# A change to a kernel

A Trainium2 kernel in Tile for eight cores. Each change is traced through the code before it is run; then its result is given, and at the end why.

## The inputs

From the reference program:

~~~python
D_MODEL = 1024
BATCH = 1
SEQ = 512
DEPTH = 2
N_GROUPS = 4
GROUP_WIDTH = D_MODEL // N_GROUPS
D_MIX = N_GROUPS * GROUP_WIDTH
HEAD_DIM = 64
N_HEADS_G = GROUP_WIDTH // HEAD_DIM
RWKV_LORA = 32
RWKV_DECAY_SCALE = math.exp(-0.5)
RWKV_LNX_EPS = 64e-5
RWKV_IN = 3 * GROUP_WIDTH + 2 * RWKV_LORA
RWKV_COLS = RWKV_IN + GROUP_WIDTH
BRANCH_COLS = 4 * GROUP_WIDTH
W_IN_COLS = RWKV_COLS + 3 * BRANCH_COLS
CONV_WIDTH = 3
MOBA_BLOCK = 256
MOBA_TOPK = 3
MOBA_QBLOCK = 128
RET_CHUNK = 128
REL_BUCKETS = 32
REL_MAX_DIST = 128
NORM_EPS = 1e-6
kernel_name = "hymba_style_rwkv7_conv_moba_retnet_hybrid"
_drawn_inputs = setup_float32
def setup_float32(seed: int = 0) -> dict:
    key = jax.random.key(0)
    ks = jax.random.split(key, 17)
    f32 = jnp.float32
    nrm = lambda k, shape: jax.random.normal(k, shape, f32)
    G, L = GROUP_WIDTH, RWKV_LORA
    return {
        "x": nrm(ks[0], (BATCH, SEQ, D_MODEL)),
        "norm_w": 1.0 + 0.02 * nrm(ks[1], (DEPTH, D_MODEL)),
        "w_in": nrm(ks[2], (DEPTH, D_MODEL, W_IN_COLS)) * D_MODEL ** -0.5,
        "w_out": nrm(ks[3], (DEPTH, D_MIX, D_MODEL)) * D_MIX ** -0.5,
        "rwkv_mu": jax.random.uniform(ks[4], (DEPTH, RWKV_IN), f32),
        "rwkv_w0": 0.5 * nrm(ks[5], (DEPTH, G)),
        "rwkv_w2": nrm(ks[6], (DEPTH, L, G)) * 0.5 * L ** -0.5,
        "rwkv_a0": 0.5 * nrm(ks[7], (DEPTH, G)),
        "rwkv_a2": nrm(ks[8], (DEPTH, L, G)) * 0.5 * L ** -0.5,
        "rwkv_k_k": 0.85 + 0.05 * nrm(ks[9], (DEPTH, G)),
        "rwkv_k_a": 1.0 + 0.05 * nrm(ks[10], (DEPTH, G)),
        "rwkv_r_k": 0.1 * nrm(ks[11], (DEPTH, N_HEADS_G, HEAD_DIM)),
        "rwkv_lnx_w": 1.0 + 0.02 * nrm(ks[12], (DEPTH, G)),
        "rwkv_lnx_b": 0.02 * nrm(ks[13], (DEPTH, G)),
        "conv_w": nrm(ks[14], (DEPTH, CONV_WIDTH, G)) * CONV_WIDTH ** -0.5,
        "rel_bias": 0.5 * nrm(ks[15], (REL_BUCKETS, N_HEADS_G)),
        "final_norm_w": 1.0 + 0.02 * nrm(ks[16], (D_MODEL,)),
    }
def setup_float32(seed=0):
    import zlib
    import numpy as np
    out = dict(_drawn_inputs(seed))
    spreads = {}
    factors = {'rwkv_k_k': 8.0,
     'rwkv_lnx_w': 6.953,
     'rwkv_lnx_b': 6.882,
     'final_norm_w': 8.165,
     'rel_bias': 3.522}
    for name, (base, spread) in spreads.items():
        noise = np.random.default_rng([zlib.crc32(name.encode()), seed]).standard_normal(out[name].shape)
        drawn = base * np.exp(spread * noise) if base else spread * noise
        out[name] = __import__('jax').numpy.asarray(drawn.astype(out[name].dtype))
    for name, factor in factors.items():
        out[name] = (out[name] * factor).astype(out[name].dtype)
    return out
def setup_inputs():
    return {k: jnp.asarray(v).astype(jnp.bfloat16) for k, v in setup_float32(0).items()}
~~~

## The kernel

This version passes the check below. Parts that the changes do not touch are left out, as marked.

~~~python
import math
import ml_dtypes
import numpy as np
import concourse.bass as bass
from concourse import mybir
bf = mybir.dt.bfloat16
f32 = mybir.dt.float32
ACT = mybir.ActivationFunctionType
OP = mybir.AluOpType
GROUPS = [list(range(8))]
T, D, L = 512, 1024, 2
C = 64
DECAY = math.exp(-0.5)
NEG = -1.0e30
NP_ = 14
(MU_R, MU_K, MU_V, MU_L, W0, A0, K_K, K_A, R_K, LNW, LNB, CW0, CW1, CW2) = range(NP_)
def input_shard_spec():
    hd = ("core_b", "hbm")
    return {
        "x": (None, ("core_a", "core_b", "hbm"), None),
        "rwkv_w0": (None, hd),
        "rwkv_w2": (None, None, hd),
# ... lines 23 to 32 left out
def _bucket(d):
    d = np.asarray(d)
    df = np.maximum(d, 1).astype(np.float32)
    large = 16 + (np.log(df / np.float32(16)) / np.float32(math.log(8.0)) * np.float32(16)).astype(np.int32)
    large = np.minimum(large, 31)
    return np.where(d < 16, d, large)
def _pack(parts, rows=128):
    offs, arrs, o = {}, [], 0
    for k, v in parts.items():
        offs[k] = (o, v.shape[1])
        arrs.append(v)
        o += v.shape[1]
    return offs, np.concatenate(arrs, 1).astype(ml_dtypes.bfloat16)
def _consts():
    eye = np.eye(128, dtype=np.float32)
    blk = np.zeros((128, 128), np.float32)
# ... lines 49 to 53 left out
    rw = {
# ... lines 55 to 58 left out
        "scanm": np.tile((np.arange(256) % 64 != 0).astype(np.float32), (128, 1)),
# ... lines 60 to 64 left out
    th = (1.0 / (10000.0 ** np.linspace(0.0, 1.0, 32, dtype=np.float32))).astype(np.float32)
# ... lines 66 to 68 left out
    at = {
        "flip": eye[::-1].copy(),
        "swp": swp,
        "cos": np.concatenate([np.ones((64, T)), cs], 0),
        "sin": np.concatenate([np.zeros((64, T)), sn], 0),
    }
# ... lines 75 to 82 left out
def _decay_tables():
    out = np.zeros((4, 128, T), np.float32)
    s = np.arange(128)[:, None]
    t = np.arange(T)[None, :]
    for h in range(4):
        lg = math.log(1.0 - 2.0 ** (-5.0 - h))
        out[h] = np.where(t >= s, np.exp(lg * np.maximum(t - s, 0)), 0.0)
    return out.reshape(512, T).astype(ml_dtypes.bfloat16)
def kernel(tc, ins, outs):
    nc = tc.nc
    V, S, G, PE = nc.vector, nc.scalar, nc.gpsimd, nc.tensor
    pid = nc.partition_id()
    (co, carr), (ro, rarr), (ao, aarr), oarr = _consts()
    NT = max(rarr.shape[1], aarr.shape[1])
# ... lines 97 to 110 left out
    SYNC = mybir.DependencyInfo(mybir.DependencyClass.Sync, mybir.DependencyReason.DATA)
    with contextlib.ExitStack() as es:
        pool = es.enter_context(tc.sbuf_pool(name="glob", bufs=1))
        dpool = es.enter_context(tc.tile_pool(name="dr", bufs=1, space=bass.MemoryType.DRAM))
        def sb(shape, dt, name):
            return pool.tile(shape, dt, name=name)
# ... lines 117 to 127 left out
        nws = [sb([128, 512], bf, f"nw{l}") for l in range(3)]
        def load_nw(l, eng):
            src = ins["norm_w"][l] if l < 2 else ins["final_norm_w"]
            src = src[0:D]
            src = bass.AP(tensor=src.tensor, offset=src.offset, ap=[[512, 2], [0, 64], [1, 512]])
            return [eng.dma_start(out=nws[l][:], in_=src)]
# ... lines 134 to 136 left out
        K = {k: cst[:, o:o + n] for k, (o, n) in co.items()}
# ... lines 138 to 140 left out
        held = []
        def load_w(l, slots, eng, hold=False):
            wv = ins["w_in"][l].rearrange("(k p) c -> p k c", p=128)
            for q in slots:
                rwo = (0, None, 256, 1088, 512, 1344, 832, 1600, 1856)[q]
                ato = (2112, 3136, 2368, 3392, 2624, 3648, 2880, 3904, 2112)[q]
                if q == 1:
                    base = isat * (ato - 768) + isat * h64 + 768
                else:
                    base = h64 + isat * (ato - rwo) + rwo
                i = eng.dma_start(out=wts[l][:, :, q, :], in_=wv[:, :, bass.ds(base, 64)])
                if hold:
                    held.append(i)
        def load_wo(l):
            wov = ins["w_out"][l].rearrange("(a e c p) n -> e a p c n", a=2, e=2, c=4, p=64)
            for e in range(2):
                for a in range(2):
                    held.append(nc.sync.dma_start(out=wos[l][64 * e:64 * e + 64, 4 * a:4 * a + 4, :], in_=wov[e, a]))
# ... lines 159 to 173 left out
        def late_params():
            for p, v in ((LNW, "rwkv_lnx_w"), (LNB, "rwkv_lnx_b")):
                held.append(nc.gpsimd.dma_start(out=prow[:, p, :], in_=ins[v][:, :]))
            held.append(nc.gpsimd.dma_start(out=prow[:, R_K, :], in_=ins["rwkv_r_k"][:, 0, :]))
            held.append(nc.gpsimd.dma_start(out=prow[:, CW0:CW0 + 3, :], in_=ins["conv_w"][:, :, :]))
            held.append(V.tensor_copy(lw[64:128, :, :], lw[0:64, :, :]))
        dect = sb([128, 512], bf, "dect")
        bv = sb([1, 640], bf, "bv")
        bdram = dpool.tile([1, 640], bf, name="bdram")
# ... lines 183 to 185 left out
        hwa = sb([128, 2, 2], f32, "hwa")
        hka = sb([128, 2, 2], f32, "hka")
        cdg = [sb([128, 3, 128], bf, f"cdg{l}") for l in range(L)]
        rblk = [sb([128, 128], bf, f"rblk{l}") for l in range(L)]
        psb0 = tc.psum_pool(name="psb0", bufs=1)
        psb = psb0.__enter__()
        NOSYNC = mybir.DependencyInfo(mybir.DependencyClass.NoSync, mybir.DependencyReason.DATA)
        def prm_cols(psum, lo, hi):
            pps = psum([128, hi - lo, 2], bf)
            for i in range(lo, hi):
                for th in range(2):
                    PE.transpose(pps[64 * th:64 * th + 64, i - lo, :], prow[:, i, :], K["eye"][0:2, 0:2])
            V.tensor_copy(prm[:, lo:hi, :], pps[:])
        def params(psum):
            prm_cols(psum, 0, A0 + 1)
            V.tensor_scalar(omu[:], prm[:, 0:4, :], -1.0, 1.0, OP.mult, OP.add)
            V.tensor_scalar(hwa[:], prm[:, W0:A0 + 1, :], 0.5, None, OP.mult)
        def params2(psum):
            prm_cols(psum, A0 + 1, NP_)
            V.tensor_scalar(hka[:, 0, :], prm[:, K_A, :], 0.5, None, OP.mult)
            V.tensor_scalar(hka[:, 1, :], prm[:, K_A, :], -0.5, 1.0, OP.mult, OP.add)
        def warm(psum, n, rhs=None, after=None):
            if rhs is None:
                rhs = last_pl[0][:].rearrange("p b t -> p (b t)")
            wps_ = psum([128, math.prod(rhs.shape[1:])])
            for i in range(n):
                for d in range(2):
                    m = PE.matmul(wps_[64 * d:64 * d + 64, :], lhsT=K["eye"][:, 64 * d:64 * d + 64], rhs=rhs, start=True, stop=True)
                    if after is not None and i + d == 0:
                        tc.add_manual_dep(m.ins, after.ins.name, NOSYNC, reason="filler behind this")
        last_pl = [None]
        def bias_table(psum):
            for i, (a, b) in enumerate(((0, 512), (512, 640))):
                bps = psum([1, 512])
                PE.matmul(bps[:, 0:b - a], lhsT=rb[:], rhs=oneh[:, a:b], start=True, stop=True)
                S.copy(bv[:, a:b], bps[:, 0:b - a])
            nc.gpsimd.dma_start(out=bdram[:], in_=bv[:])
            bsrc = bdram[0:1, 0:512]
            bsrc = bass.AP(tensor=bsrc.tensor, offset=bsrc.offset, ap=[[1, 128], [1, 512]])
            return nc.gpsimd.dma_start(out=btab[:], in_=bsrc)
        hTs = [[sb([128, 8, 4, 64], bf, f"hT{l}{d}") for d in range(2)] for l in range(L)]
# ... lines 227 to 232 left out
        mhalf = sb([128, 4], f32, "mhalf")
        V.memset(mhalf[:], -0.5)
        QRI = sb([128, 4, 3, 64], bf, "QRI")
        ysq = sb([128, 4, 65], f32, "ysq")
        HPZ = sb([128, 4, 2, 64], f32, "HPZ")
        halo = sb([128, 4], f32, "halo")
        Pt = sb([128, 4, 65], f32, "Pt")
        rsb = sb([128, 512], f32, "rsb")
        qsc = sb([128, 2], f32, "qsc")
        def init_consts():
            V.memset(ysq[:, :, 64:65], 64e-5)
            V.memset(Pt[:, :, 0:1], 1.0)
            V.memset(halo[0:64, :], 0.0)
            V.memset(rsb[0:64, :], 1.0)
            V.memset(qsc[0:64, 0:1], 0.125)
            V.memset(qsc[64:128, 0:1], 1.0)
            V.memset(qsc[0:64, 1:2], 1.0)
            V.memset(qsc[64:128, 1:2], 0.125)
        def rstd(xh, name, psb, split=False):
            ss = [pool.tile([128, 1], f32, name=f"ss{name}{h}") for h in range(2)]
            nps = psb.tile([128, 1], f32, name="nps", tag="p0")
            for h in range(2):
                junk = pool.tile([128, 256], bf, name=f"junk{h}", tag=f"junk{h}")
# ... lines 256 to 260 left out
            warm(lambda sh: psb.tile(sh, f32, name='wm', tag='p2'), 5, K["eye"].unsqueeze(1).broadcast_to([128, 2, 128]), m)
            rst = pool.tile([128, 1], f32, name=f"rst{name}")
            ms = pool.tile([128, 1], f32, name=f"ms{name}")
# ... lines 264 to 266 left out
        def boundary(xh, nw, name, psb, cc, sems, hT, split=False):
            xnw = [pool.tile([128, 256], bf, name=f"xnw{h}", tag=f"xnw{h}") for h in range(2)]
            if not split:
                V.tensor_tensor(xnw[0][:], xh[0], nw[:, 0:256], OP.mult)
            rst, mi, pw = rstd(xh, name, psb, split)
            if split:
                V.tensor_tensor(xnw[0][:], xh[0], nw[:, 0:256], OP.mult)
            x1 = V.tensor_tensor(xnw[1][:], xh[1], nw[:, 256:512], OP.mult)
            if not split:
                tc.add_manual_dep(x1.ins, mi.ins.name, NOSYNC, reason="the mean square goes first")
            rdg = pool.tile([128, 128], bf, name="rdg", tag="rdg")
            V.tensor_scalar(rdg[:], K["eye"], rst[:], None, OP.mult)
            tps = psb.tile([128, 4, 2, 64], f32, name="tps", tag="p1b")
            for b in range(4):
                m2 = PE.matmul(tps[:, b].rearrange("p d t -> p (d t)"), lhsT=xnw[b // 2][:, 128 * (b % 2):128 * (b % 2) + 128], rhs=rdg[:], start=True, stop=True)
            pls = []
            for d in range(2):
                pl = pool.tile([128, 4, 64], bf, name=f"pl{d}{name}")
                c = (S.copy if d == 0 else V.tensor_copy)(pl[:], tps[:, :, d, :])
                pls.append((pl, c))
            for d in range(2):
                cc.remote_dma_broadcast_einops(
                    hT[d][:].rearrange("p r k t -> p r (k t)"), pls[d][0][:].rearrange("p b t -> p (b t)"),
                    remote_sem=sems[d], repeat="R p f -> S p R f")
            for d in range(2):
                cc.wait_inc(sems[d], 16, acquire=[hT[d][:]])
            last_pl[0] = pls[0][0]
            if not split:
                warm(lambda sh: psb.tile(sh, f32, name="wm", tag="p2"), 8, xs[:, 0:256], m2)
            return pls[1][1], pls[0][1], m2, pw
        def rwkv(l, open_exchange):
            hT = hTs[l]
            wt = wts[l]
            def hx(k, th):
                return hT[k // 4][:, 4 * th:4 * th + 4, k % 4, :]
            def P(i):
                return prm[:, i, l:l + 1]
            with contextlib.ExitStack() as e2:
                wp = e2.enter_context(tc.sbuf_pool(name=f"rw{l}", bufs=1))
                pp = e2.enter_context(tc.psum_pool(name=f"rp{l}", bufs=1))
                def w(name, shape=(128, 256), dt=bf):
                    return wp.tile(list(shape), dt, name=f"{name}_{l}")
                cnt = [0, 0]
                def ps(shape, dt=f32):
                    cnt[0] += 1
                    return pp.tile(shape, dt, name=f"ps{cnt[0]}_{l}", tag=f"b{cnt[0] % ring[0]}")
                ring = [6]
                def side(shape, dt=f32):
                    cnt[1] += 1
                    return pp.tile(shape, dt, name=f"sd{cnt[1]}_{l}", tag=f"s{cnt[1] % 2}")
                TH = (slice(0, 64), slice(64, 128))
                def proj(wfn, half, p):
                    for k in range(4 * half, 4 * half + 4):
                        for th in range(2):
                            PE.matmul(p[TH[th]], lhsT=wfn(k), rhs=hx(k, th), start=k == 0, stop=k == 7)
                def side_half(q, half, p):
                    proj(lambda k: wt[:, k, q, :], half, p)
                def mix(p, mi, out):
                    t1 = wp.tile([128, 256], f32, name=f"mx{mi}_{l}")
                    S.activation(t1[:], p[:], ACT.Copy, scale=omu[:, mi, l:l + 1])
                    V.tensor_copy(halo[64:128, mi:mi + 1], p[0:64, 255:256])
                    V.scalar_tensor_tensor(out[:, 1:256], p[:, 0:255], P(mi), t1[:, 1:256], OP.mult, OP.add)
                    V.scalar_tensor_tensor(out[:, 0:1], halo[:, mi:mi + 1], P(mi), t1[:, 0:1], OP.mult, OP.add)
                def v3(t):
                    return t[:].rearrange("p (c t) -> p c t", c=4)
                def dmm(out, lh, rh, start=True, stop=True, cs_=range(4)):
                    for c in cs_:
                        for th in range(2):
                            PE.matmul(out(TH[th], c), lhsT=lh(TH[th], c), rhs=rh(TH[th], c), start=start, stop=stop)
                mask4 = K["mask"].rearrange("p (a t) -> p a t", a=2).unsqueeze(1).broadcast_to([128, 4, 2, 64])
                maskl4 = K["maskl"].unsqueeze(1).broadcast_to([128, 4, 64])
                eye4 = K["eye64"].unsqueeze(1).broadcast_to([128, 4, 64])
                ey = K["eye"]
                if l == 0:
                    G.tensor_copy(QRI[:, :, 2, :], eye4)
                    G.memset(HPZ[:], 0.0)
                warm(ps, 13 if l == 0 else 6)
                man = tc.manual_schedule(engines={mybir.EngineType.PE, mybir.EngineType.Activation, mybir.EngineType.DVE, mybir.EngineType.Pool})
                man.__enter__()
                wfs = [lambda k: wt[:, k, 1, :], lambda k: wt[:, k, 2, :], lambda k: wt[:, k, 0, :], lambda k: wt[:, k, 4, :]]
                lo, pk, pr, pv = [ps([128, 256]) for _ in range(4)]
                for f, p in zip(wfs, (lo, pk, pr, pv)):
                    proj(f, 0, p)
                for f, p in zip(wfs, (lo, pk, pr, pv)):
                    proj(f, 1, p)
                if l == 0:
                    params(ps)
                    warm(ps, 4)
                lm, km, rm, vm = w("lm"), w("km"), w("rm"), w("vm")
                mix(lo, MU_L, lm)
                mix(pk, MU_K, km)
                lt = w("lt")
                i = S.activation(lt[:], lm[:], ACT.Tanh)
                if l == 0:
                    late_loads(i)
                if l == 0:
                    params2(side)
                wps = ps([128, 256])
                aps = ps([128, 256])
                for th in range(2):
                    PE.matmul(wps[TH[th], :], lhsT=lw[64 * th:64 * th + 32, l, :], rhs=lt[64 * th:64 * th + 32, :], start=True, stop=True,
                              tile_position=(64 * th, 64 * th))
                for th in range(2):
                    PE.matmul(aps[TH[th], :], lhsT=lw[64 * th + 32:64 * th + 64, l, :], rhs=lm[64 * th + 32:64 * th + 64, :], start=True, stop=True,
                              tile_position=(64 * th + 32, 64 * th))
                mix(pr, MU_R, rm)
                sq = w("sq")
                S.activation(sq[:], km[:], ACT.Square, scale=P(K_K))
                pbc = side([128, 2, 256])
                pgh = side([128, 2, 256])
                pb, pc, pg, ph = pbc[:, 0], pbc[:, 1], pgh[:, 0], pgh[:, 1]
                side_half(3, 0, pb)
                nps = ps([128, 4])
                for c in range(4):
                    for th in range(2):
                        PE.matmul(nps[TH[th], c:c + 1], lhsT=sq[TH[th], 64 * c:64 * c + 64], rhs=K["blk"][TH[th], 64 * th:64 * th + 1], start=True, stop=True)
                ssb = w("ssb", (128, 4), f32)
                V.tensor_scalar(ssb[:], nps[:], 1e-24, None, OP.max)
                rin = w("rin", (128, 4))
                G.tensor_tensor(rin[:], ssb[:], mhalf[:], OP.pow)
                tw = w("tw", dt=f32)
                S.activation(tw[:], wps[:], ACT.Tanh, bias=hwa[:, 0, l:l + 1], scale=0.5)
                side_half(3, 1, pb)
                side_half(5, 0, pc)
                side_half(5, 1, pc)
                sg = w("sg", dt=f32)
                V.tensor_scalar(sg[:], tw[:], 1.0, None, OP.add)
                cs = w("cs", dt=f32)
                V.tensor_tensor_scan(cs[:], K["scanm"], sg[:], 0.0, OP.mult, OP.add)
                cs3 = cs[:].rearrange("p (c t) -> p c t", c=4)
                ta = w("ta")
                S.activation(ta[:], aps[:], ACT.Tanh, bias=hwa[:, 1, l:l + 1], scale=0.5)
                ff = w("ff")
                S.activation(ff[:], ta[:], ACT.Identity, bias=hka[:, 1, l:l + 1], scale=hka[:, 0, l:l + 1])
                pinv = w("pinv", (128, 4, 64), f32)
                S.activation(pinv[:], cs3, ACT.Exp, scale=0.5 * DECAY)
                S.activation(Pt[:, :, 1:65], cs3, ACT.Exp, scale=-0.5 * DECAY)
                kp = w("kp")
                G.tensor_tensor(kp[:], km[:], ff[:], OP.mult)
                Kt = w("Kt", (128, 4, 64))
                G.tensor_tensor(Kt[:], v3(kp), pinv[:], OP.mult)
                G.tensor_tensor(QRI[:, :, 1, :], v3(rm), Pt[:, :, 1:65], OP.mult)
                v1, v2 = w("v1", dt=f32), w("v2", (128, 257), f32)
                G.memset(v2[0:64, 0:1], 0.0)
                S.activation(v2[:, 1:257], pv[:], ACT.Copy, scale=P(MU_V))
                S.activation(v1[:], pv[:], ACT.Copy, scale=omu[:, MU_V, l:l + 1])
                G.tensor_copy(v2[64:128, 0:1], v2[0:64, 256:257])
                G.tensor_tensor(vm[:], v1[:], v2[:, 0:256], OP.add)
                ab = w("ab")
                V.scalar_tensor_tensor(v3(ab), v3(ta), 1.0, pinv[:], OP.add, OP.mult)
                rinv = ps([128, 256])
                for c in range(4):
                    for th in range(2):
                        PE.matmul(rinv[TH[th], 64 * c:64 * c + 64], lhsT=rin[TH[th], c:c + 1].broadcast_to([64, 64]), rhs=ey[TH[th], 64 * th:64 * th + 64], start=True, stop=True)
                kkn = w("kkn")
                V.scalar_tensor_tensor(kkn[:], km[:], P(K_K), rinv[:], OP.mult, OP.mult)
                nB = w("nB", (128, 4, 64))
                V.scalar_tensor_tensor(nB[:], v3(ab), -0.5, v3(kkn), OP.mult, OP.mult)
                V.tensor_tensor(QRI[:, :, 0, :], v3(kkn), Pt[:, :, 0:64], OP.mult)
                pbs, tcg, pcs, c3 = w("pbs"), w("tcg"), w("pcs"), w("c3")
                tg, pgc = w("tg"), w("pgc")
                cc_ = w("cc", (128, 258))
                cu = w("cu", (128, 258))
                side_half(6, 0, pg)
                side_half(6, 1, pg)
                side_half(7, 0, ph)
                S.copy(pbs[:], pb)
                S.copy(cc_[:, 2:258], pc)
                S.activation(tg[:], pg, ACT.Tanh, scale=0.5)
                n1p = ps([128, 4, 64])
                dmm(lambda s, c: n1p[s, c], lambda s, c: QRI[s, c, 0, :], lambda s, c: nB[s, c])
                N1 = w("N1", (128, 4, 64))
                V.tensor_tensor(N1[:], n1p[:], maskl4, OP.mult)
                MK = w("MK", (128, 4, 2, 64))
                kps = ps([128, 4, 2, 64])
                dmm(lambda s, c: kps[s, c], lambda s, c: Kt[s, c], lambda s, c: QRI[s, c, 0:2, :])
                V.tensor_tensor(MK[:], kps[:], mask4, OP.mult)
                tq = ps([128, 4, 64], bf)
                for c in range(4):
                    for th in range(2):
                        PE.transpose(tq[TH[th], c, :], QRI[TH[th], c, 0, :], ey[TH[th], 64 * th:64 * th + 64])
                X0 = w("X0", (128, 4, 2, 64))
                S.copy(X0[:, :, 0, :], tq[:])
                ntp = ps([128, 4, 64], bf)
                for c in range(4):
                    for th in range(2):
                        PE.transpose(ntp[TH[th], c, :], N1[TH[th], c, :], ey[TH[th], 64 * th:64 * th + 64])
                NT = w("NT", (128, 4, 64))
                S.copy(NT[:], ntp[:])
                Vt = w("Vt", (128, 4, 64))
                tv = ps([128, 4, 64])
                vm3 = v3(vm)
                for c in range(4):
                    for th in range(2):
                        PE.matmul(tv[TH[th], c, :], lhsT=vm3[TH[th], c, :], rhs=K["vcen"][TH[th], :], start=True, stop=True)
                S.copy(Vt[:], tv[:])
                Ktok = w("Ktok", (128, 4, 64))
                MB = w("MB", (128, 4, 2, 64))
                def tok_major(dst, src):
                    t_ = ps([128, 4, 64], bf)
                    for c in range(4):
                        for th in range(2):
                            PE.transpose(t_[TH[th], c, :], src[TH[th], c, :], ey[TH[th], 64 * th:64 * th + 64])
                    S.copy(dst, t_[:])
                def arb():
                    ab_ = ps([128, 4, 64])
                    dmm(lambda s, c: ab_[s, c], lambda s, c: nB[s, c], lambda s, c: QRI[s, c, 1, :])
                    V.tensor_tensor(MB[:, :, 0, :], ab_[:], mask4[:, :, 1, :], OP.mult)
                xprev = [X0[:, 0:2]]
                xa = lambda s, c: X0[s, c]
                def square(lev, Pn, PT_):
                    q1 = ps([128, 4, 64])
                    dmm(lambda s, c: q1[s, c], lambda s, c: Pn[s, c, :], lambda s, c: PT_[s, c, :])
                    P1 = w(f"P1{lev}", (128, 4, 64))
                    V.tensor_copy(P1[:], q1[:])
                    P0 = None
                    if lev < 4:
                        q0 = ps([128, 4, 64])
                        dmm(lambda s, c: q0[s, c], lambda s, c: PT_[s, c, :], lambda s, c: Pn[s, c, :])
                        P0 = w(f"P0{lev}", (128, 4, 64))
                        S.copy(P0[:], q0[:])
                    return P0, P1
                def apply(lev, xacc, PT_):
                    xpa, xpb = ps([128, 2, 2, 64]), ps([128, 2, 2, 64])
                    na, nb = w(f"Xa{lev}", (128, 2, 2, 64)), w(f"Xb{lev}", (128, 2, 2, 64))
                    for c in range(4):
                        for th in range(2):
# ... lines 494 to 496 left out
                            if c >= 2:
                                PE.matmul(o, lhsT=ey[s, 64 * th:64 * th + 64], rhs=xacc(s, c), start=False, stop=True)
                    V.tensor_tensor(na[:], xpa[:], xprev[0], OP.add)
                    S.copy(nb[:], xpb[:])
                    xprev[0] = na[:]
                    return lambda s, c: (na, nb)[c // 2][s, c % 2]
                Pn, PT_ = N1, NT
                Pq = square(0, Pn, PT_)
                av = ps([128, 4, 64])
                dmm(lambda s, c: av[s, c], lambda s, c: MK[s, c, 0, :], lambda s, c: Vt[s, c, :])
                S.copy(X0[:, :, 1, :], av[:])
                side_half(7, 1, ph)
                rk, gs = w("rk"), w("gs")
                gl, bg, bon = w("gl"), w("bg"), w("bon")
                G.tensor_tensor(rk[:], rm[:], kp[:], OP.mult)
                pcg_, bov = None, None
                for lev in range(5):
                    nxt = square(lev + 1, *Pq) if lev < 4 else None
                    xa = apply(lev, xa, PT_)
                    PT_ = Pq[1]
                    Pq = nxt
                    if lev == 0:
                        tok_major(Ktok[:], Kt)
                        tok_major(MB[:, :, 1, :], nB)
                        V.tensor_scalar(rblk[l][:], K["blk"], P(R_K), None, OP.mult)
                        S.copy(pgc[:], pg)
                    if lev == 1:
                        arb()
                        S.activation(tg[:], tg[:], ACT.Copy, bias=1.0)
                        S.copy(cu[:, 2:258], ph)
                        G.tensor_tensor(gs[:], tg[:], pgc[:], OP.mult)
                        G.tensor_scalar(gl[:], gs[:], P(LNW), 0.5, OP.mult, OP.mult)
                        G.tensor_tensor(cu[:, 2:258], cu[:, 2:258], cc_[:, 2:258], OP.mult)
                        G.memset(cu[0:64, 0:2], 0.0)
                        G.tensor_copy(cu[64:128, 0:2], cu[0:64, 256:258])
                    if lev >= 1 and lev < 4:
                        V.tensor_scalar(cdg[l][:, lev - 1, :], K["eye"], P(CW0 + lev - 1), None, OP.mult)
                    if lev == 4 and l == 0:
                        open_exchange()
                    if lev == 2:
                        pcg_ = side([128, 2, 256])
                        pcg, bo = pcg_[:, 0], pcg_[:, 1]
                        side_half(8, 0, pcg)
                    if lev == 3:
                        side_half(8, 1, pcg)
                        S.activation(tcg[:], pcg, ACT.Tanh, scale=0.5)
                xa = apply(5, xa, PT_)
                def ZW(s, c, a):
                    return xa(s, c)[:, a, :]
# ... lines 546 to 548 left out
                SG = w("SG", (128, 4, 2, 64))
                def gfmm(c):
                    for th in range(2):
                        s = TH[th]
                        o = (gfa, gfb)[c // 2][s, c % 2]
                        PE.matmul(o, lhsT=ZW(s, c, 0), rhs=MB[s, c, :, :], start=True, stop=c < 2)
                        if c >= 2:
                            PE.matmul(o, lhsT=ey[s, 64 * th:64 * th + 64], rhs=QRI[s, c, 1:3, :], start=False, stop=True)
# ... lines 557 to 569 left out
                def FG(s, c, a):
                    return (FGa, FGb)[c // 2][s, c % 2, a, :]
# ... lines 572 to 585 left out
                yT = pp.tile([128, 4, 64], f32, name=f"yT_{l}", tag="b4")
                yp = pp.tile([128, 4, 64], f32, name=f"yp_{l}", tag="b5")
                ring[0] = 4
                def yterm(n, th, c):
                    s = TH[th]
                    first = c == 0 and n == 0
                    last = n == (1 if th == 0 and c == 0 else 2)
                    a, b = ((lambda: (MK[s, c, 1, :], Vt[s, c, :])), (lambda: (MB[s, c, 0, :], ZW(s, c, 1))), (lambda: (FG(s, c, 0), Sx(th, c))))[n]()
                    PE.matmul(yp[s, c], lhsT=a, rhs=b, start=first, stop=last, skip_group_check=True)
                    PE.matmul(yT[s, c], lhsT=b, rhs=a, start=first, stop=last, skip_group_check=True)
                H1 = TH[1]
                S1 = w("S1", (128, 4, 64))
                def Sx(th, c):
                    return SG[TH[0], c, 0, :] if th == 0 else S1[TH[1], c, :]
# ... lines 600 to 620 left out
                GT = w("GT", (128, 3, 64))
# ... lines 622 to 650 left out
        def attn(l, open_exchange):
            hT = hTs[l]
            wt = wts[l]
            with contextlib.ExitStack() as e2:
                wp = e2.enter_context(tc.sbuf_pool(name=f"at{l}", bufs=1))
                pp = e2.enter_context(tc.psum_pool(name=f"ap{l}", bufs=1))
                def w(name, shape=(128, 512), dt=bf):
                    return wp.tile(list(shape), dt, name=f"{name}_{l}")
                cnt = [0]
                ring = [0]
                def ps(shape, dt=f32):
                    cnt[0] += 1
                    return pp.tile(shape, dt, name=f"as{cnt[0]}_{l}", tag=f"b{cnt[0] % 7}")
                U = slice(64, 128)
# ... lines 665 to 670 left out
                def proj_half(p, q, half):
                    for k in range(4 * half, 4 * half + 4):
                        PE.matmul(p[:], lhsT=wt[:, k, 2 * q:2 * q + 2, :].rearrange("p a b -> p (a b)"), rhs=hall(k), start=k == 0, stop=k == 7)
# ... lines 674 to 681 left out
                def rot_a(r, name):
                    sp = ps([128, 512])
                    PE.matmul(sp[U, :], lhsT=K["swp"][U, 64:128], rhs=r[U, :], start=True, stop=True)
                    t1, t2 = w(name + "1"), w(name + "2")
                    G.tensor_tensor(t1[U, :], r[U, :], K["cos"][U, :], OP.mult)
                    V.tensor_tensor(t2[U, :], sp[U, :], K["sin"][U, :], OP.mult)
                    return t1, t2
                def rot_b(t, name):
                    ro = w(name + "3")
                    V.tensor_tensor(ro[U, :], t[0][U, :], t[1][U, :], OP.add)
                    return ro
                pvt = ps([128, 4, 128])
                def vproj(tt):
                    for k in range(8):
                        for e in range(2):
                            PE.matmul(pvt[64 * e:64 * e + 64, tt, :], lhsT=hT[k // 4][:, 2 * tt + e, k % 4, :], rhs=wt[:, k, 4:6, :], start=k == 0, stop=k == 7)
                scs, mxs, exs, ens = {}, {}, {}, {}
                PT = w("PT", (128, 4, 512))
                def score(i):
                    n = 128 * (i + 1)
                    sc = ps([128, 512])
                    PE.matmul(sc[:, 0:n], lhsT=K["flip"], rhs=btab[:, 512 - n:512], start=True, stop=False)
                    PE.matmul(sc[:, 0:n], lhsT=qr[0:64, 128 * i:128 * i + 128], rhs=kr[0:64, 0:n], start=False, stop=True)
                    scs[i] = sc
                def soft(i):
                    n = 128 * (i + 1)
                    mx = w(f"mx{i}", (128, 1), f32)
                    V.tensor_reduce(mx[:], scs[i][:, 0:n], mybir.AxisListType.X, OP.max, negate=True)
                    ex = w(f"ex{i}", (128, n))
                    sm = w(f"sm{i}", (128, 1), f32)
                    S.activation(ex[:], scs[i][:, 0:n], ACT.Exp, bias=mx[:], accum_out=sm[:])
                    exs[i] = (ex, sm)
                def normp(i):
                    n = 128 * (i + 1)
                    ex, sm = exs[i]
                    rc = w(f"rc{i}", (128, 1), f32)
                    V.reciprocal(rc[:], sm[:])
                    en = w(f"en{i}", (128, n))
                    V.tensor_scalar(en[:], ex[:], rc[:], None, OP.mult)
                    ens[i] = en
                def trans(i):
                    tp = ps([128, 4, 128], bf)
                    for kb in range(i + 1):
                        PE.transpose(tp[:, kb, :], ens[i][:, 128 * kb:128 * kb + 128], K["eye"])
                    (V.tensor_copy if i % 2 == 0 else S.copy)(PT[:, 0:i + 1, 128 * i:128 * i + 128], tp[:, 0:i + 1, :])
# ... lines 727 to 740 left out
                RT = w("RT", (128, 4, 512))
# ... lines 742 to 754 left out
                po = pp.tile([128, 512], f32, name=f"po_{l}", tag="b7")
# ... lines 756 to 793 left out
        for p, v in ((K_K, "rwkv_k_k"), (K_A, "rwkv_k_a")):
            i = nc.gpsimd.dma_start(out=prow[:, p, :], in_=ins[v][:, :])
            tc.add_manual_dep(i.ins, pw.ins.name, NOSYNC, reason="behind the first norm")
        late_params()
        load_w(0, [3, 5], nc.sync, hold=True)
        held.append(nc.sync.dma_start(out=tcst[:, NT1:NT], in_=tdram[bass.ds(isat * 128, 128), NT1:NT]))
        load_w(0, [6, 7, 8], nc.sync, hold=True)
        held.append(nc.sync.dma_start(out=dect[:], in_=ddram[bass.ds((pid % 4) * 128, 128), :]))
        held.extend(load_nw(1, nc.sync))
        def late_loads(after):
            n = len(held)
            load_wo(0)
            load_w(1, [1, 2, 0, 4, 3, 5, 6, 7, 8], nc.sync, hold=True)
            held.extend(load_nw(2, nc.sync))
            load_wo(1)
            for i in held[n:]:
                tc.add_manual_dep(i.ins, after.ins.name, SYNC, reason="behind the loads of this layer")
        for i in held:
            tc.add_manual_dep(i.ins, plc.ins.name, SYNC, reason="after the first exchange starts")
        psb0.__exit__(None, None, None)
        plf = last_pl[0]
        def layers(mixer, cc):
# ... lines 816 to 818 left out
            def open_exchange():
                cc.remote_dma_broadcast_einops(first[:], warmup8[:], remote_sem=cc.sems[6], repeat="R p f -> S p R f")
                cc.wait_inc(cc.sems[6], 16, acquire=[first[:]])
            for l in range(L):
                mixer(l, open_exchange)
                yall = yalls[l]
                cc.remote_dma_broadcast_einops(yall[:], ymine[:], remote_sem=cc.sems[l], rearrange="R p (S t) -> S p R t")
                cc.wait_inc(cc.sems[l], 16, acquire=[yall[:]])
                psbc = tc.psum_pool(name=f"psb{l + 1}{an}", bufs=1)
                psb = psbc.__enter__()
                ops_ = [psb.tile([128, 256], f32, name=f"ops{h}", tag=("p1", "p3")[h]) for h in range(2)]
                for h in range(2):
                    for n, xa in enumerate(xadd):
                        for d in range(2):
                            PE.matmul(ops_[h][64 * d:64 * d + 64, :], lhsT=K["eye"][:, 64 * d:64 * d + 64], rhs=xa[h], start=n == 0, stop=False)
                for h in range(2):
                    for r in range(8):
# ... lines 836 to 838 left out
                warm(lambda sh: psb.tile(sh, f32, name="wm", tag="p2"), 2, xs[:, 0:256], m)
                xh = [o[:] for o in ops_]
                if l == 0:
                    boundary(xh, nws[1], f"1{an}", psb, cc, cc.sems[2:4], hTs[1])
                    his, los = [], []
                    for h in range(2):
                        xhi = sb([128, 256], bf, f"xhi{h}{an}")
                        S.copy(xhi[:], xh[h])
                        xlo = sb([128, 256], bf, f"xlo{h}{an}")
                        V.tensor_tensor(xlo[:], xh[h], xhi[:], OP.subtract)
                        his.append(xhi[:])
                        los.append(xlo[:])
                    xadd = [his, los]
                else:
                    rst, _, _ = rstd(xh, f"2{an}", psb)
                    for d in range(2):
                        h = sb([128, 256], bf, f"hn{d}{an}")
                        V.scalar_tensor_tensor(h[:], xh[d], rst[:], nws[2][:, 256 * d:256 * d + 256], OP.mult, OP.mult)
                        cc.remote_dma_broadcast_einops(fin[d][:], h[:], remote_sem=cc.sems[4 + d], repeat="R p f -> S p R f")
                    for d in range(2):
                        cc.wait_inc(cc.sems[4 + d], 16, acquire=[fin[d][:]])
                psbc.__exit__(None, None, None)
        with tc.collective(replica_groups=GROUPS, shared_outs=[yalls[0][:], yalls[1][:], hTs[1][0][:], hTs[1][1][:], fin[0][:], fin[1][:], first[:]], sems=7) as cc:
# ... lines 862 to 870 left out
~~~

## The check

Each version is built for the chip and then run in the instruction-level simulator with its race detector on. The run must end, and the outputs must be finite and agree with the reference within bounds. A version can fail by a data race, a semaphore race, a deadlock, NaN or inf, wrong values, a read of memory that it has not written, or a refusal by the build. The simulator fills memory that was never written with NaN and refuses most reads of bytes that still belong to an earlier tile. Tile gives a tile its slot at its first write; tiles of one tag take their slots in the order in which the code first writes them, while other ready work may be reordered; a deadlock over slots is found when the kernel is built.

## Change 1, to the kernel above

~~~diff
--- before.py
+++ after.py
@@ -323,10 +323,10 @@
                     proj(lambda k: wt[:, k, q, :], half, p)
                 def mix(p, mi, out):
                     t1 = wp.tile([128, 256], f32, name=f"mx{mi}_{l}")
+                    V.tensor_copy(halo[64:128, mi:mi + 1], p[0:64, 255:256])
                     S.activation(t1[:], p[:], ACT.Copy, scale=omu[:, mi, l:l + 1])
-                    V.tensor_copy(halo[64:128, mi:mi + 1], p[0:64, 255:256])
                     V.scalar_tensor_tensor(out[:, 1:256], p[:, 0:255], P(mi), t1[:, 1:256], OP.mult, OP.add)
-                    V.scalar_tensor_tensor(out[:, 0:1], halo[:, mi:mi + 1], P(mi), t1[:, 0:1], OP.mult, OP.add)
+                    G.tensor_scalar(out[:, 0:1], halo[:, mi:mi + 1], P(mi), t1[:, 0:1], OP.mult, OP.add)
                 def v3(t):
                     return t[:].rearrange("p (c t) -> p c t", c=4)
                 def dmm(out, lh, rh, start=True, stop=True, cs_=range(4)):
@@ -343,24 +343,33 @@
                 warm(ps, 13 if l == 0 else 6)
                 man = tc.manual_schedule(engines={mybir.EngineType.PE, mybir.EngineType.Activation, mybir.EngineType.DVE, mybir.EngineType.Pool})
                 man.__enter__()
-                wfs = [lambda k: wt[:, k, 1, :], lambda k: wt[:, k, 2, :], lambda k: wt[:, k, 0, :], lambda k: wt[:, k, 4, :]]
-                lo, pk, pr, pv = [ps([128, 256]) for _ in range(4)]
-                for f, p in zip(wfs, (lo, pk, pr, pv)):
-                    proj(f, 0, p)
-                for f, p in zip(wfs, (lo, pk, pr, pv)):
-                    proj(f, 1, p)
+                pk, lo, pr, pv = [ps([128, 256]) for _ in range(4)]
+                for q, p in ((2, pk), (1, lo), (0, pr)):
+                    side_half(q, 0, p)
+                for q, p in ((2, pk), (1, lo), (0, pr)):
+                    side_half(q, 1, p)
+                side_half(4, 0, pv)
                 if l == 0:
-                    params(ps)
-                    warm(ps, 4)
+                    params(side)
+                    params2(side)
+                    warm(side, 4)
                 lm, km, rm, vm = w("lm"), w("km"), w("rm"), w("vm")
+                mix(pk, MU_K, km)
                 mix(lo, MU_L, lm)
-                mix(pk, MU_K, km)
+                sq = w("sq")
+                S.activation(sq[:], km[:], ACT.Square, scale=P(K_K))
+                nps = ps([128, 4])
+                for c in range(4):
+                    for th in range(2):
+                        PE.matmul(nps[TH[th], c:c + 1], lhsT=sq[TH[th], 64 * c:64 * c + 64], rhs=K["blk"][TH[th], 64 * th:64 * th + 1], start=True, stop=True)
+                ssb = w("ssb", (128, 4), f32)
+                V.tensor_scalar(ssb[:], nps[:], 1e-24, None, OP.max)
+                rin = w("rin", (128, 4))
+                G.tensor_tensor(rin[:], ssb[:], mhalf[:], OP.pow)
                 lt = w("lt")
                 i = S.activation(lt[:], lm[:], ACT.Tanh)
                 if l == 0:
                     late_loads(i)
-                if l == 0:
-                    params2(side)
                 wps = ps([128, 256])
                 aps = ps([128, 256])
                 for th in range(2):
@@ -369,40 +378,41 @@
                 for th in range(2):
                     PE.matmul(aps[TH[th], :], lhsT=lw[64 * th + 32:64 * th + 64, l, :], rhs=lm[64 * th + 32:64 * th + 64, :], start=True, stop=True,
                               tile_position=(64 * th + 32, 64 * th))
-                mix(pr, MU_R, rm)
-                sq = w("sq")
-                S.activation(sq[:], km[:], ACT.Square, scale=P(K_K))
+                side_half(4, 1, pv)
                 pbc = side([128, 2, 256])
                 pgh = side([128, 2, 256])
                 pb, pc, pg, ph = pbc[:, 0], pbc[:, 1], pgh[:, 0], pgh[:, 1]
-                side_half(3, 0, pb)
-                nps = ps([128, 4])
-                for c in range(4):
-                    for th in range(2):
-                        PE.matmul(nps[TH[th], c:c + 1], lhsT=sq[TH[th], 64 * c:64 * c + 64], rhs=K["blk"][TH[th], 64 * th:64 * th + 1], start=True, stop=True)
-                ssb = w("ssb", (128, 4), f32)
-                V.tensor_scalar(ssb[:], nps[:], 1e-24, None, OP.max)
-                rin = w("rin", (128, 4))
-                G.tensor_tensor(rin[:], ssb[:], mhalf[:], OP.pow)
                 tw = w("tw", dt=f32)
                 S.activation(tw[:], wps[:], ACT.Tanh, bias=hwa[:, 0, l:l + 1], scale=0.5)
-                side_half(3, 1, pb)
-                side_half(5, 0, pc)
-                side_half(5, 1, pc)
+                ta = w("ta")
+                S.activation(ta[:], aps[:], ACT.Tanh, bias=hwa[:, 1, l:l + 1], scale=0.5)
+                ff = w("ff")
+                S.activation(ff[:], ta[:], ACT.Identity, bias=hka[:, 1, l:l + 1], scale=hka[:, 0, l:l + 1])
                 sg = w("sg", dt=f32)
                 V.tensor_scalar(sg[:], tw[:], 1.0, None, OP.add)
                 cs = w("cs", dt=f32)
                 V.tensor_tensor_scan(cs[:], K["scanm"], sg[:], 0.0, OP.mult, OP.add)
                 cs3 = cs[:].rearrange("p (c t) -> p c t", c=4)
-                ta = w("ta")
-                S.activation(ta[:], aps[:], ACT.Tanh, bias=hwa[:, 1, l:l + 1], scale=0.5)
-                ff = w("ff")
-                S.activation(ff[:], ta[:], ACT.Identity, bias=hka[:, 1, l:l + 1], scale=hka[:, 0, l:l + 1])
+                mix(pr, MU_R, rm)
+                rinv = ps([128, 256])
+                for c in range(4):
+                    for th in range(2):
+                        PE.matmul(rinv[TH[th], 64 * c:64 * c + 64], lhsT=rin[TH[th], c:c + 1].broadcast_to([64, 64]), rhs=ey[TH[th], 64 * th:64 * th + 64], start=True, stop=True)
+                kp = w("kp")
+                G.tensor_tensor(kp[:], km[:], ff[:], OP.mult)
                 pinv = w("pinv", (128, 4, 64), f32)
                 S.activation(pinv[:], cs3, ACT.Exp, scale=0.5 * DECAY)
                 S.activation(Pt[:, :, 1:65], cs3, ACT.Exp, scale=-0.5 * DECAY)
-                kp = w("kp")
-                G.tensor_tensor(kp[:], km[:], ff[:], OP.mult)
+                side_half(3, 0, pb)
+                side_half(3, 1, pb)
+                side_half(5, 0, pc)
+                kkn = w("kkn")
+                V.scalar_tensor_tensor(kkn[:], km[:], P(K_K), rinv[:], OP.mult, OP.mult)
+                abk = w("abk")
+                V.scalar_tensor_tensor(abk[:], ta[:], 1.0, kkn[:], OP.add, OP.mult)
+                nB = w("nB", (128, 4, 64))
+                V.scalar_tensor_tensor(nB[:], v3(abk), -0.5, pinv[:], OP.mult, OP.mult)
+                V.tensor_tensor(QRI[:, :, 0, :], v3(kkn), Pt[:, :, 0:64], OP.mult)
                 Kt = w("Kt", (128, 4, 64))
                 G.tensor_tensor(Kt[:], v3(kp), pinv[:], OP.mult)
                 G.tensor_tensor(QRI[:, :, 1, :], v3(rm), Pt[:, :, 1:65], OP.mult)
@@ -412,47 +422,27 @@
                 S.activation(v1[:], pv[:], ACT.Copy, scale=omu[:, MU_V, l:l + 1])
                 G.tensor_copy(v2[64:128, 0:1], v2[0:64, 256:257])
                 G.tensor_tensor(vm[:], v1[:], v2[:, 0:256], OP.add)
-                ab = w("ab")
-                V.scalar_tensor_tensor(v3(ab), v3(ta), 1.0, pinv[:], OP.add, OP.mult)
-                rinv = ps([128, 256])
-                for c in range(4):
-                    for th in range(2):
-                        PE.matmul(rinv[TH[th], 64 * c:64 * c + 64], lhsT=rin[TH[th], c:c + 1].broadcast_to([64, 64]), rhs=ey[TH[th], 64 * th:64 * th + 64], start=True, stop=True)
-                kkn = w("kkn")
-                V.scalar_tensor_tensor(kkn[:], km[:], P(K_K), rinv[:], OP.mult, OP.mult)
-                nB = w("nB", (128, 4, 64))
-                V.scalar_tensor_tensor(nB[:], v3(ab), -0.5, v3(kkn), OP.mult, OP.mult)
-                V.tensor_tensor(QRI[:, :, 0, :], v3(kkn), Pt[:, :, 0:64], OP.mult)
                 pbs, tcg, pcs, c3 = w("pbs"), w("tcg"), w("pcs"), w("c3")
                 tg, pgc = w("tg"), w("pgc")
                 cc_ = w("cc", (128, 258))
                 cu = w("cu", (128, 258))
-                side_half(6, 0, pg)
-                side_half(6, 1, pg)
-                side_half(7, 0, ph)
+                n1p, ntp = ps([128, 4, 64]), ps([128, 4, 64])
+                dmm(lambda s, c: n1p[s, c], lambda s, c: QRI[s, c, 0, :], lambda s, c: nB[s, c])
+                dmm(lambda s, c: ntp[s, c], lambda s, c: nB[s, c], lambda s, c: QRI[s, c, 0, :])
+                N1, NT = w("N1", (128, 4, 64)), w("NT", (128, 4, 64))
+                V.tensor_tensor(N1[:], n1p[:], maskl4, OP.mult)
+                V.tensor_tensor(NT[:], ntp[:], mask4[:, :, 0, :], OP.mult)
                 S.copy(pbs[:], pb)
-                S.copy(cc_[:, 2:258], pc)
-                S.activation(tg[:], pg, ACT.Tanh, scale=0.5)
-                n1p = ps([128, 4, 64])
-                dmm(lambda s, c: n1p[s, c], lambda s, c: QRI[s, c, 0, :], lambda s, c: nB[s, c])
-                N1 = w("N1", (128, 4, 64))
-                V.tensor_tensor(N1[:], n1p[:], maskl4, OP.mult)
+                side_half(5, 1, pc)
                 MK = w("MK", (128, 4, 2, 64))
                 kps = ps([128, 4, 2, 64])
                 dmm(lambda s, c: kps[s, c], lambda s, c: Kt[s, c], lambda s, c: QRI[s, c, 0:2, :])
-                V.tensor_tensor(MK[:], kps[:], mask4, OP.mult)
                 tq = ps([128, 4, 64], bf)
                 for c in range(4):
                     for th in range(2):
                         PE.transpose(tq[TH[th], c, :], QRI[TH[th], c, 0, :], ey[TH[th], 64 * th:64 * th + 64])
                 X0 = w("X0", (128, 4, 2, 64))
                 S.copy(X0[:, :, 0, :], tq[:])
-                ntp = ps([128, 4, 64], bf)
-                for c in range(4):
-                    for th in range(2):
-                        PE.transpose(ntp[TH[th], c, :], N1[TH[th], c, :], ey[TH[th], 64 * th:64 * th + 64])
-                NT = w("NT", (128, 4, 64))
-                S.copy(NT[:], ntp[:])
                 Vt = w("Vt", (128, 4, 64))
                 tv = ps([128, 4, 64])
                 vm3 = v3(vm)
@@ -502,10 +492,13 @@
                     return lambda s, c: (na, nb)[c // 2][s, c % 2]
                 Pn, PT_ = N1, NT
                 Pq = square(0, Pn, PT_)
+                V.tensor_tensor(MK[:], kps[:], mask4, OP.mult)
+                side_half(6, 0, pg)
                 av = ps([128, 4, 64])
                 dmm(lambda s, c: av[s, c], lambda s, c: MK[s, c, 0, :], lambda s, c: Vt[s, c, :])
                 S.copy(X0[:, :, 1, :], av[:])
-                side_half(7, 1, ph)
+                S.copy(cc_[:, 2:258], pc)
+                side_half(6, 1, pg)
                 rk, gs = w("rk"), w("gs")
                 gl, bg, bon = w("gl"), w("bg"), w("bon")
                 G.tensor_tensor(rk[:], rm[:], kp[:], OP.mult)
@@ -518,19 +511,23 @@
                     if lev == 0:
                         tok_major(Ktok[:], Kt)
                         tok_major(MB[:, :, 1, :], nB)
-                        V.tensor_scalar(rblk[l][:], K["blk"], P(R_K), None, OP.mult)
+                        side_half(7, 0, ph)
+                        S.activation(tg[:], pg, ACT.Tanh, scale=0.5)
                         S.copy(pgc[:], pg)
+                        G.tensor_scalar(rblk[l][:], K["blk"], P(R_K), None, OP.mult)
+                        for j in range(3):
+                            G.tensor_scalar(cdg[l][:, j, :], K["eye"], P(CW0 + j), None, OP.mult)
                     if lev == 1:
                         arb()
+                        side_half(7, 1, ph)
                         S.activation(tg[:], tg[:], ACT.Copy, bias=1.0)
+                        G.tensor_tensor(gs[:], tg[:], pgc[:], OP.mult)
+                    if lev == 2:
                         S.copy(cu[:, 2:258], ph)
-                        G.tensor_tensor(gs[:], tg[:], pgc[:], OP.mult)
                         G.tensor_scalar(gl[:], gs[:], P(LNW), 0.5, OP.mult, OP.mult)
                         G.tensor_tensor(cu[:, 2:258], cu[:, 2:258], cc_[:, 2:258], OP.mult)
                         G.memset(cu[0:64, 0:2], 0.0)
                         G.tensor_copy(cu[64:128, 0:2], cu[0:64, 256:258])
-                    if lev >= 1 and lev < 4:
-                        V.tensor_scalar(cdg[l][:, lev - 1, :], K["eye"], P(CW0 + lev - 1), None, OP.mult)
                     if lev == 4 and l == 0:
                         open_exchange()
                     if lev == 2:
@@ -839,13 +836,15 @@
                 warm(lambda sh: psb.tile(sh, f32, name="wm", tag="p2"), 2, xs[:, 0:256], m)
                 xh = [o[:] for o in ops_]
                 if l == 0:
-                    boundary(xh, nws[1], f"1{an}", psb, cc, cc.sems[2:4], hTs[1])
+                    pc1, pc0, _, _ = boundary(xh, nws[1], f"1{an}", psb, cc, cc.sems[2:4], hTs[1])
                     his, los = [], []
                     for h in range(2):
                         xhi = sb([128, 256], bf, f"xhi{h}{an}")
-                        S.copy(xhi[:], xh[h])
+                        c = S.copy(xhi[:], xh[h])
+                        tc.add_manual_dep(c.ins, pc0.ins.name, NOSYNC, reason="behind the exchange")
                         xlo = sb([128, 256], bf, f"xlo{h}{an}")
-                        V.tensor_tensor(xlo[:], xh[h], xhi[:], OP.subtract)
+                        c = V.tensor_tensor(xlo[:], xh[h], xhi[:], OP.subtract)
+                        tc.add_manual_dep(c.ins, pc1.ins.name, NOSYNC, reason="behind the exchange")
                         his.append(xhi[:])
                         los.append(xlo[:])
                     xadd = [his, los]
~~~

### Trace

**Step 1. The diff, hunk by hunk.**
- `mix`: the halo copy goes before the ScalarE read, and the column-0 combine moves from VectorE to GpSimd as `tensor_scalar` with two pointer scalars.
- Projections: order becomes pk, lo, pr. `pv` is split into halves, and `params`, `params2` and `warm` use the `side` ring (s0, s1) instead of `ps`.
- `sq`, `nps`, `ssb`, `rin` move before `lt`, while `mix(pr)`, `rinv`, `kkn`, `ta` and `ff` change places.
- `ab` becomes `abk`, and `nB` is formed in another association.
- `NT` comes from a second product `ntp` (now f32) instead of a transpose.
- `MK` is formed after `square(0)`, and the halves of slots 5, 6, 7 move later.
- `rblk` and `cdg` move to GpSimd at level 0. `cu` and `gl` move to level 2.
- In `layers`, NoSync edges go from the boundary's copies to `xhi` and `xlo`.

**Step 2. Is the new GpSimd instruction legal?** `G.tensor_scalar(out[:, 0:1], halo[:, mi:mi + 1], P(mi), t1[:, 0:1], OP.mult, OP.add)` touches only `halo`, `prm`, `t1` and an SBUF output, so no PSUM reaches GpSimd. It gives halo·mu + t1, the old formula. The Trainium skill's VectorE page says two `[P, 1]` scalars must share a dtype. `t1` is f32; the line that allocates `prm` is left out, so its dtype stays open. `prm` feeds the activation's `scale=P(K_K)` as a pointer, beside `omu` in the same role, and nothing printed contradicts f32. This is a small residual risk.

**Step 3. Who writes `halo` and `t1` before that read?** `halo[0:64]` is zeroed in `init_consts`. `halo[64:128, mi]` is written by `V.tensor_copy(halo[64:128, mi:mi + 1], p[0:64, 255:256])`, and `t1` by ScalarE. These are tile accesses, so Tile adds the cross-engine waits. VectorE writes `out[:, 1:256]` and GpSimd `out[:, 0:1]`; the bytes are disjoint. The two engines reading `p` share a bank, and Tile serialises same-bank pairs of engines.

**Step 4. The `ps` ring, six slots.** `warm` is 1 (b1); pk 2 (b2), lo 3 (b3), pr 4 (b4), pv 5 (b5), nps 6 (b0), wps 7 (b1), aps 8 (b2), rinv 9 (b3), n1p 10 (b4), ntp 11 (b5), kps 12 (b0), tq 13 (b1), tv 14 (b2). Does any need a slot whose reader comes later?
- aps needs pk's readers, all in `mix(pk)`.
- rinv needs lo's readers, in `mix(lo)`.
- n1p needs pr's, and `mix(pr)` stands before rinv.
- ntp needs pv's readers, the `v2` and `v1` activations, which precede it.
- kps needs nps's reader `ssb`; tq needs wps's reader `tw`; tv needs aps's reader `ta`. All are earlier.

Every slot wait looks backwards in program order.

**Step 5. `kps` lives longer now; does the ring wrap onto it?** `square(0)` takes 15 (b3, old rinv, read by `kkn`) and 16 (b4, old n1p, read by `N1`). Then `V.tensor_tensor(MK[:], kps[:], mask4, OP.mult)` is issued, and `av` is 17 (b5, old ntp, read by `NT`). The next b0 is 18, `square(1)` at level 0, after MK. At level 0 the two tiles of `apply` are 20 (b2) and 21 (b3), and `tok_major` takes 22 and 23. No cycle appears.

**Step 6. Do later fixed tags shift?** The count at `tv` was 14 in the old layer 1 (1+4+2+1+1+1+1+1+1+1) and 16 in layer 0, which had two more from `params` and `warm`. It is 14 in both now, so the later mapping with `yT` on b4 and `yp` on b5 equals the one the old layer 1 used. The levels keep the same `ps` calls.

**Step 7. The `side` ring.** Layer 0: params 1 (s1), params2 2 (s0), warm 3 (s1), pbc 4 (s0), pgh 5 (s1), pcg_ 6 (s0). pcg_ needs pbc's readers, `pbs` and `S.copy(cc_[:, 2:258], pc)`; the latter is before the level loop and pcg_ is first written at level 2. Layer 1: pbc s1, pgh s0, pcg_ s1, by the same argument. `S.copy(cu[:, 2:258], ph)` at level 2 precedes any later tile.

**Step 8. Accumulation bits in the shared banks.** The first matmul of pc has `start` and clears the bank's bits in its quadrants. pb's two halves are both issued before `side_half(5, 0, pc)`, so no partial sum of pb is lost. `S.copy(pbs[:], pb)` comes between pc's halves; it changes no bits, and Tile orders it against both. pg is complete after `side_half(6, 1, pg)`, before ph starts. `pv` sits alone in b5 between its halves, so the intervening matmuls clear nothing there.

**Step 9. Does `params2` read rows that come too late?** It transposes `prow` columns 6..13. Their DMAs are issued from GpSimd before the layers, ordered behind `pw` or `plc`, not behind `late_loads`. So `sq` using `P(K_K)` and `ff` using `hka` have an earlier writer and no cycle through `lt`. `params2` stands before `sq`, whose scale needs it.

**Step 10. Engine orders under the manual schedule.** ScalarE: pk, lo, sq, lt, tw, ta, ff, pr, pinv, Pt, v2, v1, pbs, X0. VectorE: the mixes, ssb, sg, cs, pr, kkn, abk, nB, QRI0, N1, NT. PE: nps after sq, wps and aps, pv's second half, rinv, pb, pc, n1p, ntp. GpSimd: column 0 of pk and lo, rin, column 0 of pr, kp, Kt, QRI1, vm. Each consumer follows its producer in the traced order, so, with every slot wait looking backwards too (step 4), the fixed per-engine orders cannot close a cycle.

**Step 11. Values of `nB` and `NT`.** `abk` is (ta+1)·kkn and `nB` multiplies by -0.5 and `pinv`: the same product, with a different bf16 rounding point. `ntp` is nBᵀ·QRI0, the transpose of n1p. Its mask is `mask4[:, :, 0, :]`, the one MK uses for the [source, target] layout of Ktᵀ·QRI0, as needed. The mask constants are in left-out lines, but MK fixes the orientation.

**Step 12. Moved tail.** `rblk` and `cdg` read SBUF constants and `prm` written by `params2`. `gs` follows `tg` plus one and `pgc`; `gl` and the `cu` product follow their writers, with `cc_` copied before the loop.

**Step 13. The boundary edges.** `boundary` returns `pls[1][1], pls[0][1]`: VectorE's copy, then ScalarE's. `xhi` on ScalarE hangs on pc0 and `xlo` on VectorE on pc1; both NoSync edges stay on one engine and point backwards. True data dependences remain Tile's.

**Step 14. Forecast.** No fault was met. The riskiest new access is the two-pointer-scalar GpSimd instruction, whose operands are closed as SBUF and written by step 3's lines, with `prm`'s dtype unprinted. The longer-lived `kps` is closed by MK standing before `square(1)`. A pass is expected.

Verdict before the run: it passes the check (chance of passing: 83 in 100).

### Result

The version passed the check.

## Why change 1 passed

A near version deadlocked:

~~~text
concourse.bass_interp.DeadlockException: Deadlock detected!
Tile ps10_0_444 (needed by I-447, InstMatmult from kernel.py::379) is waiting for a slot of tag 'b4' of pool 'rp0' (bufs=1); all of that tag's slots are held by ps4_0_291.
If the tiles on a line above must be live at the same time, raise bufs= for their tag or give some of them another tag.
Core 0, ins I-448, InstMatmult from kernel.py::379 deadlocked waiting for instruction I-447, InstMatmult from kernel.py::379 to start in instruction I-448
Core 0, ins I-449, InstMatmult from kernel.py::321 deadlocked waiting for instruction I-448, InstMatmult from kernel.py::379 to start in instruction I-449
[cut]
~~~

From that version to this one:

~~~diff
--- before.py
+++ after.py
@@ -351,7 +351,7 @@
                 side_half(4, 0, pv)
                 if l == 0:
-                    params(ps)
+                    params(side)
                     params2(side)
-                    warm(ps, 4)
+                    warm(side, 4)
                 lm, km, rm, vm = w("lm"), w("km"), w("rm"), w("vm")
                 mix(pk, MU_K, km)
~~~

The `ps` ring has six tags, so a tile's slot follows from how many `ps` calls precede it. In this version `warm` is 1, `pk`, `lo`, `pr`, `pv` are 2 to 5, `nps` 6, `wps` 7, `aps` 8 (b2). Its b2 predecessor is `pk`, whose readers all stand in `mix(pk, MU_K, km)`, earlier. `pr` holds b4 until `n1p`, tile 10, and `mix(pr, MU_R, rm)` comes before `n1p`.

The near version's `params(ps)` and `warm(ps, 4)` take numbers 6 and 7 in layer 0. That makes `nps` 8, `wps` 9 and `aps` 10, which lands on b4, still held by `pr` (tile 4). The message says exactly this: `ps10_0_444` waits for b4, held by `ps4_0_291`. `pr` is released only after its ScalarE read in `mix(pr, ...)`, which the manual schedule keeps behind `S.activation(ta[:], aps[:], ACT.Tanh, ...)`. That activation needs `aps`, so the wait closes on itself. I-449 from `proj` behind it is likely the second half of `pv`.

`params(side)` and `warm(side, 4)` keep both tiles out of the ring. The deciding rule is a slot per tag, freed only after every access of its holder, reads and writes; the message and the code show `pr` holding b4.

On a chip. No chip run of this version is shown, and a pass in the simulator leaves that open.

The trace in hindsight. Step 4 decided it: it walked the six slots and found that `aps` meets `pk` and that only `n1p` meets `pr`, which is the wait the near version breaks. It did not say what one or two extra `ps` tiles in layer 0 would do, and step 14 named the GpSimd instruction as riskiest, not this slot.

Step 1 is false in "`params`, `params2` and `warm` use the `side` ring (s0, s1) instead of `ps`": `params2(side)` already stood in the old code, so only `params` and `warm` moved.

Step 2 left the dtype of `prm` open and step 11 the mask constants, both in left-out lines. The pass settles that the build accepts the instruction and that the values agree.

To carry over. When tiles are added to or reordered in a counter-driven ring of PSUM tags with a fixed engine order, number every tile in each layer and check that every access of the previous holder, reads and writes on each engine, comes in the traced order before the new tile's first write.
